# A change to a kernel

A Trainium2 kernel in raw Bass. Each change is traced through the code before it is run; then its result is given, and at the end why.

## The inputs

From the reference program:

~~~python
D_MODEL = 1024
BATCH = 1
SEQ = 256
DEPTH = 2
BRANCH_W = 512
N_BRANCH = 3
CONV_K = 3
POOL_WINDOWS = (2, 4, 8, 16)
N_POOL_GROUPS = 4
POOL_GROUP_W = BRANCH_W // N_POOL_GROUPS
N_HEADS = 8
N_KV_HEADS = 2
HEAD_DIM = 64
KV_W = N_KV_HEADS * HEAD_DIM
WINDOW = 128
BLOCK = 128
ROPE_THETA = 10000.0
NEG_INF = -1e30
D_FF = 3584
N_EXPERTS = 8
TOP_K = 2
D_FF_EXPERT = 1792
PLE_DIM = 256
EPS = 1e-6
OFF_CONV_C = BRANCH_W
OFF_CONV_U = 2 * BRANCH_W
OFF_POOL = 3 * BRANCH_W
OFF_Q = OFF_POOL + BRANCH_W
OFF_K = OFF_Q + N_HEADS * HEAD_DIM
OFF_V = OFF_K + KV_W
OFF_GATE = OFF_V + KV_W
D_IN = OFF_GATE + N_BRANCH * D_MODEL
kernel_name = 'hybrid_conv_pool_swa_moe_trunk'
_drawn_inputs = setup_inputs
def setup_inputs(seed: int = 0) -> dict:
    key = jax.random.key(seed)
    ks = jax.random.split(key, 24)
    def nrm(k, shape, scale):
        return jax.random.normal(k, shape, jnp.float32) * scale
    def gain(k, shape):
        return 1.0 + 0.01 * jax.random.normal(k, shape, jnp.float32)
    n_dense = (DEPTH + 1) // 2
    n_moe = DEPTH // 2
    return {
        'x': nrm(ks[0], (BATCH, SEQ, D_MODEL), 1.0),
        'p': nrm(ks[1], (DEPTH, BATCH, SEQ, PLE_DIM), 1.0),
        'positions': jnp.broadcast_to(jnp.arange(SEQ, dtype=jnp.int32), (BATCH, SEQ)),
        'norm_mix_g': gain(ks[2], (DEPTH, D_MODEL)),
        'w_in': nrm(ks[3], (DEPTH, D_MODEL, D_IN), D_MODEL ** -0.5),
        'conv_w': nrm(ks[4], (DEPTH, CONV_K, BRANCH_W), CONV_K ** -0.5),
        'pool_w': nrm(ks[5], (DEPTH, N_POOL_GROUPS, POOL_GROUP_W, POOL_GROUP_W), POOL_GROUP_W ** -0.5),
        'pool_scale': 1.0 + 0.1 * jax.random.normal(ks[6], (DEPTH, BRANCH_W), jnp.float32),
        'attn_sinks': nrm(ks[7], (DEPTH, N_HEADS), 1.0),
        'w_branch': nrm(ks[8], (DEPTH, N_BRANCH, BRANCH_W, D_MODEL), BRANCH_W ** -0.5),
        'w_out': nrm(ks[9], (DEPTH, D_MODEL, D_MODEL), D_MODEL ** -0.5),
        'norm_ffn_g': gain(ks[10], (DEPTH, D_MODEL)),
        'ffn_w_gu': nrm(ks[11], (n_dense, D_MODEL, 2 * D_FF), D_MODEL ** -0.5),
        'ffn_w_down': nrm(ks[12], (n_dense, D_FF, D_MODEL), D_FF ** -0.5),
        'moe_router': nrm(ks[13], (n_moe, D_MODEL, N_EXPERTS), D_MODEL ** -0.5),
        'moe_w_gu': nrm(ks[14], (n_moe, N_EXPERTS, D_MODEL, 2 * D_FF_EXPERT), D_MODEL ** -0.5),
        'moe_w_down': nrm(ks[15], (n_moe, N_EXPERTS, D_FF_EXPERT, D_MODEL), D_FF_EXPERT ** -0.5),
        'norm_ple_g': gain(ks[16], (DEPTH, D_MODEL)),
        'ple_w_proj': nrm(ks[17], (DEPTH, PLE_DIM, D_MODEL), PLE_DIM ** -0.5),
        'ple_w_gate': nrm(ks[18], (DEPTH, D_MODEL, D_MODEL), D_MODEL ** -0.5),
        'final_norm_g': gain(ks[19], (D_MODEL,)),
    }
def setup_inputs(seed=0):
    import zlib
    import numpy as np
    out = dict(_drawn_inputs(seed))
    spreads = {}
    factors = {'norm_mix_g': 2.716,
     'attn_sinks': 19.205,
     'norm_ffn_g': 13.046,
     'norm_ple_g': 200.0,
     'final_norm_g': 182.558,
     'p': 3.937,
     'ple_w_proj': 3.944,
     'ple_w_gate': 5.795}
    for name, (base, spread) in spreads.items():
        noise = np.random.default_rng([zlib.crc32(name.encode()), seed]).standard_normal(out[name].shape)
        drawn = base * np.exp(spread * noise) if base else spread * noise
        out[name] = __import__('jax').numpy.asarray(drawn.astype(out[name].dtype))
    for name, factor in factors.items():
        out[name] = (out[name] * factor).astype(out[name].dtype)
    return out
~~~

## The kernel

This version passes the check below. Parts that the changes do not touch are left out, as marked.

~~~python
from contextlib import ExitStack
import numpy as np
import concourse.bass as bass
from concourse import mybir
F32 = mybir.dt.float32
F32R = mybir.dt.float32r
I32 = mybir.dt.int32
U32 = mybir.dt.uint32
ALU = mybir.AluOpType
ACT = mybir.ActivationFunctionType
AX = mybir.AxisListType
P = 128
D = 1024
SEQ = 256
NB = SEQ // P
KD = D // P
DEPTH = 2
BW = 512
CH = BW // P
HEADS, KV_HEADS, HD = 8, 2, 64
HALF = HD // 2
D_FF = 3584
EXPERTS = 8
D_FFE = 1792
PLE = 256
EPS = 1e-6
NEG = -1e30
OFF_POOL, OFF_Q, OFF_K, OFF_GATE = 1536, 2048, 2560, 2816
RAW, SPLIT = 7, 3
TILE = 2048
BODY_F = 7
BODY_TILES = 3 * BODY_F
MIX, ATT, ATT_OUT = 2, 1, 11
OUT_BANKS = (2, 0)
PROJ_BANKS = [(0, 2), (2, 0)]
SCATTER_BANKS = (0, 2)
T_CHAN = 3
T_GATE = T_CHAN + 8
T_OUT = T_GATE + 18
FFN_BODIES = [D_FF // (256 * BODY_F), EXPERTS]
T_FFN = [T_OUT + 4, T_OUT + 5]
T_PROJ = [T_FFN[0] + BODY_TILES * FFN_BODIES[0], T_OUT + 4]
T_PLE = [T_PROJ[0] + 1, T_FFN[1] + BODY_TILES * FFN_BODIES[1]]
LAYER_T0 = [0, T_PLE[0] + 4]
N_TILES = LAYER_T0[1] + T_PLE[1] + 4
def swiglu_blocks(moe, kind, f):
    if moe:
        return (0,) if kind == "" else ()
    if f:
        return (0, 1) if kind == "" else ()
    return {"a": (), "b": (0,), "": (1,)}[kind]
# ... lines 52 to 70 left out
    if not moe:
        s.append(("turn", "", BODY_F - 1))
    s.append(("tile", "d", BODY_F - 1))
    s.append(("close", "", 0))
    return s
def turn_order(n):
    if n % 4 == 1:
        return [(b, half) for half in range(2) for b in range(NB)]
    return [(b, half) for b in range(NB) for half in range(2)]
def turn_bank(n, blk, half):
    return (6 + blk, OUT_BANKS[blk])[half] if n == 2 else (6, 4)[half] + blk
def trunk(nc, x, p, positions, norm_mix_g, w_in, conv_w, pool_w, pool_scale, attn_sinks, w_branch,
          w_out, norm_ffn_g, ffn_w_gu, ffn_w_down, moe_router, moe_w_gu, moe_w_down, norm_ple_g,
          ple_w_proj, ple_w_gate, final_norm_g, inv_freq, out):
    ctx = ExitStack()
    with ctx:
        def sb(name, shape, dt=F32):
            return ctx.enter_context(nc.sbuf_tensor(name, shape, dt))
        def sem(name):
            return ctx.enter_context(nc.semaphore(name))
        raw = sb("raw", [P, RAW, TILE])
        split = sb("split", [P, SPLIT, 2, TILE], F32R)
        X = sb("X", [P, NB, D])
        Y = sb("Y", [P, NB, D])
        M = sb("M", [P, NB, D])
        g_row = sb("g_row", [P, D])
# ... lines 97 to 117 left out
        ones = sb("ones", [P, P])
# ... lines 119 to 121 left out
        pos_i = sb("pos_i", [P, NB], I32)
        pos_f = sb("pos_f", [P, NB])
        freq = sb("freq", [P, HALF])
        ang = sb("ang", [P, 2, NB, HALF])
# ... lines 126 to 128 left out
        ms = sb("ms", [P, NB, 2])
        rstd = sb("rstd", [P, 2])
        power = sb("power", [P, 1])
# ... lines 132 to 148 left out
        G = sb("G", [P, NB, P], F32R)
        GT = sb("GT", [P, SEQ], F32R)
        w_slot = sb("w_slot", [P, 1])
        q_rot = Y[:, 0, :].rearrange("p (b n) -> p b n", b=NB)
        p_sb = upool[:, 0:NB, 16:]
# ... lines 154 to 168 left out
        ps = ctx.enter_context(nc.psum_tensor("ps", [P, 8, 512], F32))
        landed = [sem(f"landed{i}") for i in range(RAW)]
        hi_ready, lo_ready, tile_used = sem("hi_ready"), sem("lo_ready"), sem("tile_used")
        consts = sem("consts")
        cstep = sem("cstep")
        x_in = [sem(f"x_in{b}") for b in range(NB)]
        pos_in, small_in, g_in = sem("pos_in"), sem("small_in"), sem("g_in")
        g_first = sem("g_first")
        p_in = [sem(f"p_in{l}") for l in range(DEPTH)]
        dve_step = sem("dve_step")
        rope_ang, rope_ready = sem("rope_ang"), sem("rope_ready")
        ms_plus = sem("ms_plus")
        ms_ready, rstd_ready, y_ready = sem("ms_ready"), sem("rstd_ready"), sem("y_ready")
        turned, hT_hi, hT_lo = sem("turned"), sem("hT_hi"), sem("hT_lo")
        p_turned, pT_hi, pT_lo = sem("p_turned"), sem("pT_hi"), sem("pT_lo")
# ... lines 184 to 224 left out
        STREAMS = {1: (landed, hi_ready, lo_ready, tile_used),
                   2: (landed2, hi_ready2, lo_ready2, tile_used2)}
        def slot(t, s, n):
            return split[:, t % SPLIT, s, :].rearrange("p (k n) -> p k n", n=n)
        def raw_slot(t, n):
            return raw[:, t % RAW, :].rearrange("p (k n) -> p k n", n=n)
        def wait_product(eng, b, last, signal, n, t, i=0, per=0, stream=1):
            if b == last:
                eng.wait_ge(STREAMS[stream][3], t + 1 + i * per)
            else:
                eng.wait_ge(signal, n)
        def wait_half(eng, b, nh, signal, n0, t, i=0, per=0):
            if (b, nh) == (NB - 1, 1):
                eng.wait_ge(tile_used, t + 1 + i * per)
            else:
                eng.wait_ge(signal, n0 + 2 * b + nh + 1)
        def cols(nh):
            return slice(nh * 512, (nh + 1) * 512)
        def scores_of(u):
            return sc[:, :] if u % 3 == 2 else tmp[:, u % 3 * 512:(u % 3 + 1) * 512]
        def halves(a):
            return a.rearrange("p (h n) -> p h n", h=2)
        def two_banks(b0):
            return ps[:, b0:b0 + 2, :]
        block = ctx.enter_context(nc.Block())
        @block.sync
        def _(sp):
            def fetch(t, parts, i=0, per=0, stream=1):
                land, _, lo, _ = STREAMS[stream]
                if t >= RAW:
                    sp.wait_ge(lo, t - RAW + 1 + i * per)
                for dst, src in parts:
                    sp.dma_start(dst, src).then_inc(land[t % RAW], 32 // len(parts))
            def rows(w, k0, nk, c0, n):
                return w[k0 * P:(k0 + nk) * P, c0:c0 + n].rearrange("(k p) n -> p k n", p=P)
            def ffn(stream, t0, w_gu, w_down, d_ff, f0, i=0):
# ... lines 261 to 277 left out
            def experts(stream, t0):
                with sp.Fori(0, EXPERTS) as e:
                    gu = moe_w_gu[0, bass.ds(e, 1)].rearrange("e k n -> (e k) n")
                    dn = moe_w_down[0, bass.ds(e, 1)].rearrange("e k n -> (e k) n")
                    ffn(stream, t0, gu, dn, D_FFE, 0, e)
            for b in range(NB):
                sp.dma_start(X[:, b, :], x[0, b * P:(b + 1) * P, :]).then_inc(x_in[b], 16)
            for l in range(DEPTH):
                t = LAYER_T0[l]
                w = w_in[l]
                for i in range(2):
                    fetch(t + i, [(raw_slot(t + i, 512), rows(w, 4 * i, 4, OFF_Q, 512))])
                fetch(t + 2, [(raw_slot(t + 2, 256), rows(w, 0, KD, OFF_K, 256))])
                for j, c0 in enumerate((512, 768, 1024, 1280, 0, 256, OFF_POOL, OFF_POOL + 256)):
                    u = t + T_CHAN + j
                    fetch(u, [(raw_slot(u, 256), rows(w, 0, KD, c0, 256))])
                for r in range(3):
                    for nh in range(2):
                        u = t + T_GATE + 3 * (2 * r + nh)
# ... lines 297 to 308 left out
                if l:
                    experts(1, t + T_FFN[1])
                    sp.wait_ge(routed, 1)
                    more = sp.value_load(more_i[0:1, 0:1], min_val=0, max_val=1)
                    with sp.If(more > 0):
                        sp.wait_ge(lo_ready, u)
                        for land in landed2:
                            sp.sem_inc(land, 32 * (BODY_TILES // RAW))
                        experts(2, BODY_TILES)
                        sp.wait_ge(lo_ready2, (EXPERTS + 1) * BODY_TILES)
                for i in range(4):
                    fetch(u + i, [(raw_slot(u + i, D), rows(ple_w_gate[l], 2 * i, 2, 0, D))])
            for b in range(NB):
                for nh in range(2):
                    sp.wait_ge(y_ready, 2 * (6 * NB + b) + nh + 1)
                    sp.dma_start(out[0, b * P:(b + 1) * P, cols(nh)], Y[:, b, cols(nh)]).then_inc(stored, 16)
            sp.wait_ge(stored, 2 * 16 * NB)
        gains = [norm_mix_g[0:1, :], norm_ffn_g[0:1, :], norm_ple_g[0:1, :],
                 norm_mix_g[1:2, :], norm_ffn_g[1:2, :], norm_ple_g[1:2, :],
                 final_norm_g.rearrange("(a n) -> a n", a=1)]
        def on_all(row):
            return row.broadcast_to([P, row.shape[-1]])
        @block.gpsimd
        def _(pool):
            pool.memset(power[:, :], -0.5).then_inc(consts, 1)
            pool.memset(ident[:, :], 0.0).then_inc(cstep, 1)
            pool.memset(below[:, :], 1.0).then_inc(cstep, 1)
            pool.memset(mask[:, :], 0.0).then_inc(cstep, 1)
            pool.memset(ones[:, :], 1.0).then_inc(consts, 1)
            pool.memset(upool[:, :, 0:16], 0.0).then_inc(consts, 1)
            pool.memset(wsum[:, :, 0:16], 0.0).then_inc(consts, 1)
            pool.memset(kT[:, :, :, :], 0.0).then_inc(consts, 1)
            pool.iota(slot_row[:, :], pattern=[[1, P]], base=0, channel_multiplier=0,
                      allow_small_or_imprecise_dtypes=True).then_inc(consts, 1)
            pool.wait_ge(cstep, 3)
            pool.affine_select(out=ident[:, :], in_=ident[:, :], compare_op=ALU.not_equal, fill=1.0,
                               base=0, pattern=[[-1, P]], channel_multiplier=1).then_inc(consts, 1)
            pool.affine_select(out=below[:, :], in_=below[:, :], compare_op=ALU.is_gt, fill=0.0,
                               base=0, pattern=[[1, P]], channel_multiplier=-1).then_inc(consts, 1)
            pool.affine_select(out=mask[:, :], in_=mask[:, :], compare_op=ALU.is_gt, fill=NEG,
                               base=0, pattern=[[1, SEQ]], channel_multiplier=-1).then_inc(cstep, 1)
            pool.wait_ge(cstep, 4)
            pool.affine_select(out=mask[:, :], in_=mask[:, :], compare_op=ALU.is_ge, fill=NEG,
                               base=P, pattern=[[-1, SEQ]], channel_multiplier=1).then_inc(consts, 1)
            pool.wait_ge(consts, 9)
            def layer_loads(l):
                if l:
                    pool.wait_ge(mixed_done, l)
                    pool.wait_ge(pool_lo, 2 * l)
                    pool.wait_ge(conv_lo, 2 * l)
                    pool.wait_ge(probs, 6 * l)
                pool.dma_start(poolw_sb[:, :, :], pool_w[l].rearrange("g c d -> c g d")).then_inc(small_in, 16)
                for k in range(3):
                    pool.dma_start(convw_sb[:, :, k], conv_w[l, k].rearrange("(c p) -> p c", p=P),
                                   allow_slow_non_contiguous=True
                                   ).then_inc(small_in, 16)
                pool.dma_start(pscale_sb[:, :], pool_scale[l].rearrange("(c p) -> p c", p=P),
                               allow_slow_non_contiguous=True
                               ).then_inc(small_in, 16)
                pool.dma_start(sinks_sb[:, :], on_all(attn_sinks[l:l + 1, :])).then_inc(small_in, 16)
            def rms(n):
                for b in range(NB):
                    pool.wait_ge(ms_ready, 2 * (NB * n + b + 1))
                    pool.tensor_scalar(rstd[:, b:b + 1], ms[:, b, 0:1], ms[:, b, 1:2], EPS, ALU.add, ALU.add
                                       ).then_inc(ms_plus, 1)
                    pool.wait_ge(ms_plus, NB * n + b + 1)
                    pool.tensor_tensor(rstd[:, b:b + 1], rstd[:, b:b + 1], power[:, :], ALU.pow
                                       ).then_inc(rstd_ready, 1)
                if n == 0:
                    layer_loads(0)
                    pool.dma_start(router_sb[:, :, :],
                                   moe_router[0].rearrange("(k p) e -> p k e", p=P)).then_inc(small_in, 16)
                if n + 1 < len(gains):
                    pool.wait_ge(y_ready, 2 * NB * (n + 1))
                    pool.dma_start(g_row[:, :], on_all(gains[n + 1])).then_inc(g_in, 16)
            done = [0]
            def chain(ins):
                done[0] += 1
                ins.then_inc(pool_step, 1)
                pool.wait_ge(pool_step, done[0])
# ... lines 389 to 407 left out
            for l in range(DEPTH):
                for n in range(3):
# ... lines 410 to 416 left out
                    if l == 0 and n == 1:
                        layer_loads(1)
                        pool.wait_ge(pooled_ready, CH)
                        pool.dma_start(p_sb, p[1, 0].rearrange("(b p) n -> p b n", p=P)).then_inc(p_in[1], 16)
            rms(6)
        @block.scalar
        def _(act):
            def split_hi(t, i=0, per=0, stream=1):
                land, hi, _, used = STREAMS[stream]
                visits = BODY_TILES // RAW if per else 0
                act.wait_ge(land[t % RAW], 32 * (t // RAW + 1) + i * (32 * visits))
                if t >= SPLIT:
                    act.wait_ge(used, t - SPLIT + 1 + i * per)
                act.activation(split[:, t % SPLIT, 0, :], raw[:, t % RAW, :], ACT.Copy).then_inc(hi, 1)
            def turn_hi(n, places=None):
                for at, (b, half) in enumerate(turn_order(n)):
                    if places is None or at in places:
                        act.wait_ge(turned, 4 * n + at + 1)
                        act.activation(hT[:, 0, 4 * half:4 * half + 4, b * P:(b + 1) * P],
                                       ps[:, turn_bank(n, b, half), :].rearrange("p (k n) -> p k n", k=4),
                                       ACT.Copy).then_inc(hT_hi, 1)
            def mean_square(b, nh, ready, count):
                act.wait_ge(ready, count)
                act.activation(Y[:, b, cols(nh)], X[:, b, cols(nh)], ACT.Square, scale=D ** -0.5,
                               accum_out=ms[:, b, nh:nh + 1]).then_inc(ms_ready, 1)
            def yn_hi_of(b):
                act.wait_ge(y_ready, 2 * (NB * 4 + b + 1))
                act.activation(yn[:, 0, b], Y[:, b, :], ACT.Copy).then_inc(yn_hi, 1)
            def proj_out_of(l, b):
                wait_half(act, b, 1, proj_done, 3 * l, LAYER_T0[l] + T_PROJ[l])
                act.activation(halves(M[:, b, :]), two_banks(PROJ_BANKS[l][b]), ACT.Copy
                               ).then_inc(proj_out, 1)
            def p_hi(l, bank):
                act.wait_ge(p_turned, l + 1)
                act.activation(pT[:, 0], ps[:, bank, :].rearrange("p (k n) -> p k n", k=2), ACT.Copy
                               ).then_inc(pT_hi, 1)
            def softmax_exp(l, u):
                nh, n = (4, P) if u < 2 else (2, SEQ)
                h0 = 4 * u if u < 2 else 2 * (u - 2)
                act.wait_ge(masked, 6 * l + u + 1)
                for h in range(nh):
                    s = scores_of(u)[:, h * n:(h + 1) * n]
                    act.activation(s, s, ACT.Exp, bias=nmx[:, u % 2, h:h + 1],
                                   accum_out=den[:, u % 2, h:h + 1])
                act.activation(esk[:, u % 2, 0:nh], esk[:, u % 2, 0:nh], ACT.Exp).then_inc(exped, 1)
            def body(s, nb, moe, t0, i, last_split):
                stream = 2 if s == 2 else 1
                aT = aT_moe if moe else aT_dense
                j = 0
                for step, kind, f in body_schedule(moe):
                    if step == "swiglu" or (step == "tile" and kind == "b"):
                        for b in swiglu_blocks(moe, kind, f):
                            wait_product(act, b, nb - 1, gu_done, f + 1 + i * BODY_F,
                                         t0 + (3 * f if f else 1), i, BODY_TILES, stream)
                            bank = 4 + (f % 2 if moe else b)
                            act.activation(sg[:, b, 0:256], ps[:, bank, 0:256], ACT.Silu
                                           ).then_inc(silu_ready[s], 1)
                    if step == "tile":
                        if j + 2 < BODY_TILES + last_split:
                            split_hi(t0 + j + 2, i, BODY_TILES, stream)
                        j += 1
                    elif step == "turn":
                        act.wait_ge(a_turned[s], f + 1 + i * BODY_F)
                        act.activation(aT[:, f % 2, 0], ps[:, 6 + f % 2, 0:nb * SEQ].rearrange(
                            "p (k n) -> p k n", k=2), ACT.Copy).then_inc(aT_hi[s], 1)
                    elif step == "route":
                        act.wait_ge(route_done[s], 1 + i)
                        act.activation(GT[:, :], ps[:, 2, 0:SEQ], ACT.Copy).then_inc(gT_ready[s], 1)
                    elif step == "gather":
                        gather_hi(s, 2 + i * 2)
                    elif step == "close" and moe:
                        act.wait_ge(ws_ready[s], 1 + i)
                        for nh in range(2):
                            if nh:
                                act.wait_ge(STREAMS[stream][3], t0 + BODY_TILES + i * BODY_TILES)
                            else:
                                act.wait_ge(half_down[s], 1 + i)
                            act.activation(ye[:, 0, nh * 512:(nh + 1) * 512], ps[:, nh, :], ACT.Copy,
                                           scale=w_slot[:, 0:1]).then_inc(ye_hi[s], 1)
            def gather_hi(s, n):
                for half in range(2):
                    act.wait_ge(gathered[s], n + half + 1)
                    act.activation(xe[:, 0, 4 * half:4 * half + 4, :],
                                   ps[:, 2 + half, :].rearrange("p (k n) -> p k n", k=4), ACT.Copy
                                   ).then_inc(xe_hi[s], 1)
            def experts(s, t0):
                gather_hi(s, 0)
                if s == 2:
                    act.wait_ge(tile_used, LAYER_T0[1] + T_PLE[1])
                    act.sem_inc(hi_ready2, BODY_TILES)
                    for t in range(2):
                        split_hi(BODY_TILES + t, stream=2)
                with act.Fori(0, EXPERTS - 1) as e:
                    body(s, 1, True, t0, e, 2)
                body(s, 1, True, t0, EXPERTS - 1, 0)
            act.dma_start(pos_i[:, :], positions[0].rearrange("(b p) -> p b", p=P),
                          allow_slow_non_contiguous=True).then_inc(pos_in, 16)
            act.dma_start(freq[:, :], on_all(inv_freq)).then_inc(pos_in, 16)
            act.dma_start(g_row[:, :], on_all(gains[0])).then_inc(g_first, 16)
            act.dma_start(p_sb, p[0, 0].rearrange("(b p) n -> p b n", p=P)).then_inc(p_in[0], 16)
            for b in range(NB):
                for nh in range(2):
                    mean_square(b, nh, x_in[b], 16)
            split_hi(0)
            turn_hi(0)
            split_hi(1)
            act.wait_ge(rope_ang, 1)
            act.activation(sin2[:, :, 1, :], ang[:, 0], ACT.Sin).then_inc(rope_ready, 1)
            act.activation(sin2[:, :, 0, :], ang[:, 0], ACT.Sin, scale=-1.0).then_inc(rope_ready, 1)
            act.activation(cos1[:, :, :], ang[:, 1], ACT.Sin).then_inc(rope_ready, 1)
            for l in range(DEPTH):
                t0 = LAYER_T0[l]
# ... lines 529 to 532 left out
                for b in range(NB):
                    wait_product(act, b, NB - 1, kv_done, l + 1, t0 + 2)
                    act.activation(v_sb[:, b, :], ps[:, 2 + b, P:2 * P], ACT.Copy).then_inc(v_ready, 1)
                for j in range(8):
                    split_hi(t0 + T_CHAN + j + 2)
# ... lines 538 to 656 left out
        def _(dve):
            done = [0]
            def chain(ins):
                done[0] += 1
                ins.then_inc(dve_step, 1)
                dve.wait_ge(dve_step, done[0])
            def split_lo(t, i=0, per=0, stream=1):
                _, hi, lo, _ = STREAMS[stream]
                dve.wait_ge(hi, t + 1 + i * per)
                dve.tensor_tensor(split[:, t % SPLIT, 1, :], raw[:, t % RAW, :],
                                  split[:, t % SPLIT, 0, :].bitcast(F32), ALU.subtract).then_inc(lo, 1)
            def norm(n, b):
                if n:
                    dve.wait_ge(g_in, 16 * n)
                else:
                    dve.wait_ge(g_first, 16)
                dve.wait_ge(rstd_ready, NB * n + b + 1)
                for nh in range(2):
                    dve.scalar_tensor_tensor(out=Y[:, b, cols(nh)], in0=X[:, b, cols(nh)],
                                             scalar=rstd[:, b:b + 1], in1=g_row[:, cols(nh)],
                                             op0=ALU.mult, op1=ALU.mult).then_inc(y_ready, 1)
            def turn_lo(n, places=None):
                for at, (b, half) in enumerate(turn_order(n)):
                    if places is None or at in places:
                        dve.wait_ge(hT_hi, 4 * n + at + 1)
                        ks = slice(4 * half, 4 * half + 4)
                        dve.tensor_tensor(hT[:, 1, ks, b * P:(b + 1) * P],
                                          ps[:, turn_bank(n, b, half), :].rearrange("p (k n) -> p k n", k=4),
                                          hT[:, 0, ks, b * P:(b + 1) * P].bitcast(F32), ALU.subtract
                                          ).then_inc(hT_lo, 1)
            def yn_lo_of(b):
                dve.wait_ge(yn_hi, b + 1)
                dve.tensor_tensor(yn[:, 1, b], Y[:, b, :], yn[:, 0, b].bitcast(F32), ALU.subtract
                                  ).then_inc(yn_lo, 1)
            def p_lo(l, bank):
                dve.wait_ge(pT_hi, l + 1)
                dve.tensor_tensor(pT[:, 1], ps[:, bank, :].rearrange("p (k n) -> p k n", k=2),
                                  pT[:, 0].bitcast(F32), ALU.subtract).then_inc(pT_lo, 1)
            def add_half_to_x(b, nh, bank, signal):
                dve.tensor_tensor(X[:, b, cols(nh)], ps[:, bank, :], X[:, b, cols(nh)], ALU.add
                                  ).then_inc(signal, 1)
            def add_to_x(b, b0, signal):
                dve.tensor_tensor(halves(X[:, b, :]), two_banks(b0), halves(X[:, b, :]), ALU.add
                                  ).then_inc(signal, 1)
# ... lines 701 to 717 left out
            def take_probs(l, u):
                dve.wait_ge(pr_turned, 6 * l + u + 1)
                dve.tensor_copy(prT[:, :, :], ps[:, 7, :].rearrange("p (c n) -> p c n", c=4)
                                ).then_inc(prT_ready, 1)
# ... lines 722 to 738 left out
            def scale_probs(l, u):
                nh = 4 if u < 2 else 2
                dve.wait_ge(exped, 6 * l + u + 1)
                chain(dve.tensor_tensor(rden[:, 0:nh], den[:, u % 2, 0:nh], esk[:, u % 2, 0:nh], ALU.add))
                chain(dve.reciprocal(rden[:, 0:nh], rden[:, 0:nh]))
                s3 = scores_of(u).rearrange("p (h n) -> p h n", h=nh)
                for h in range(nh):
                    ins = dve.tensor_scalar(s3[:, h, :], s3[:, h, :], rden[:, h:h + 1], None, ALU.mult)
                ins.then_inc(probs, 1)
            def build_g(s, col, signal):
                for b in range(NB):
                    ins = dve.tensor_scalar(G[:, b, :], slot_row[:, :], rank[:, b, bass.ds(col, 1)], None,
                                            ALU.is_equal)
                ins.then_inc(signal, 1)
            def gather_lo(s, n):
                for half in range(2):
                    dve.wait_ge(xe_hi[s], n + half + 1)
                    ks = slice(4 * half, 4 * half + 4)
                    dve.tensor_tensor(xe[:, 1, ks, :], ps[:, 2 + half, :].rearrange("p (k n) -> p k n", k=4),
                                      xe[:, 0, ks, :].bitcast(F32), ALU.subtract).then_inc(xe_lo[s], 1)
            def body(s, nb, moe, t0, i, last_split):
                stream = 2 if s == 2 else 1
                aT = aT_moe if moe else aT_dense
                j = 0
                for step, kind, f in body_schedule(moe):
                    if step == "swiglu" or (step == "tile" and kind == "b"):
                        for b in swiglu_blocks(moe, kind, f):
                            dve.wait_ge(silu_ready[s], nb * f + b + 1 + i * (nb * BODY_F))
                            bank = 4 + (f % 2 if moe else b)
                            dve.tensor_tensor(tmp[:, b * 256:(b + 1) * 256], ps[:, bank, 256:512],
                                              sg[:, b, 0:256], ALU.mult).then_inc(act_ready[s], 1)
                    if step == "tile":
                        if j + 2 < BODY_TILES + last_split:
                            split_lo(t0 + j + 2, i, BODY_TILES, stream)
                        j += 1
                    elif step == "turn":
                        dve.wait_ge(aT_hi[s], f + 1 + i * BODY_F)
                        dve.tensor_tensor(aT[:, f % 2, 1], ps[:, 6 + f % 2, 0:nb * SEQ].rearrange(
                            "p (k n) -> p k n", k=2), aT[:, f % 2, 0].bitcast(F32), ALU.subtract
                            ).then_inc(aT_lo[s], 1)
                    elif step == "scatter":
                        dve.wait_ge(scattered[s], f + 1 + i * NB)
                        add_to_x(f, SCATTER_BANKS[f], x_ffn[s])
                    elif step == "route":
                        dve.wait_ge(gT_ready[s], 2 + i)
                        dve.tensor_copy(w_slot[:, :], ps[:, 2, SEQ:SEQ + 1]).then_inc(ws_ready[s], 1)
                        build_g(s, i + 1 + (EXPERTS if s == 2 else 0), g_ready[s])
                    elif step == "gather":
                        gather_lo(s, 2 + i * 2)
                    elif step == "close" and moe:
                        for nh in range(2):
                            dve.wait_ge(ye_hi[s], nh + 1 + i * 2)
                            cols = slice(nh * 512, (nh + 1) * 512)
                            dve.scalar_tensor_tensor(out=ye[:, 1, cols], in0=ps[:, nh, :],
                                                     scalar=w_slot[:, 0:1], in1=ye[:, 0, cols].bitcast(F32),
                                                     op0=ALU.mult, op1=ALU.subtract).then_inc(ye_lo[s], 1)
                    elif step == "close":
                        for b in range(nb):
                            for nh in range(2):
                                wait_half(dve, b, nh, down_done, 3 * i, t0 + BODY_TILES - 1, i, BODY_TILES)
                                add_half_to_x(b, nh, 2 * b + nh, x_ffn[s])
# ... lines 800 to 816 left out
            PI = float(np.pi)
            def parts(value, bits, count):
                got = []
                for _ in range(count):
                    e = int(np.floor(np.log2(abs(value))))
                    q = 2.0 ** (e - bits + 1)
                    got.append(float(np.floor(value / q) * q))
                    value -= got[-1]
                return got
            dve.wait_ge(pos_in, 32)
            chain(dve.tensor_copy(pos_f[:, :], pos_i[:, :]))
            for b in range(NB):
                ins = dve.tensor_scalar(ang[:, 0, b, :], freq[:, :], pos_f[:, b:b + 1], None, ALU.mult)
            chain(ins)
            def take_off(period, bits, count):
                chain(dve.tensor_scalar(turns[:, 0], ang[:, 0], 1.0 / period, 12582912.0, ALU.mult, ALU.add))
                chain(dve.tensor_scalar(turns[:, 0], turns[:, 0], -12582912.0, None, ALU.add))
                for part in parts(period, bits, count):
                    chain(dve.scalar_tensor_tensor(out=ang[:, 0], in0=turns[:, 0], scalar=-part, in1=ang[:, 0],
                                                   op0=ALU.mult, op1=ALU.add))
            take_off(4096 * 2 * PI, 7, 6)
            for b in range(NB):
                norm(0, b)
            turn_lo(0, (0, 1))
            split_lo(0)
            turn_lo(0, (2, 3))
            take_off(2 * PI, 11, 4)
            chain(dve.tensor_scalar(ang[:, 1], ang[:, 0], PI / 2, None, ALU.add))
            chain(dve.tensor_scalar(turns[:, 1], ang[:, 1], PI, -2 * PI, ALU.is_gt, ALU.mult))
            chain(dve.tensor_tensor(ang[:, 1], ang[:, 1], turns[:, 1], ALU.add))
            dve.tensor_scalar(ang[:, :, :, :], ang[:, :, :, :], 3.1415925, -3.1415925, ALU.min, ALU.max
                              ).then_inc(rope_ang, 1)
            dve.wait_ge(consts, 9)
            chain(dve.tensor_scalar(rcount[:, :], slot_row[:, 0:16], 1.0, None, ALU.add))
            dve.reciprocal(rcount[:, :], rcount[:, :]).then_inc(rcount_ready, 1)
            split_lo(1)
            for l in range(DEPTH):
                t0 = LAYER_T0[l]
                split_lo(t0 + 2)
                if l == 0:
                    p_lo(0, 4)
                split_lo(t0 + 3)
# ... lines 859 to 871 left out
                for j in range(8):
                    split_lo(t0 + T_CHAN + j + 2)
                    cs = slice(2 * (j % 2), 2 * (j % 2) + 2)
                    if j in (2, 3):
                        dve.wait_ge(tile_used, t0 + T_CHAN + j + 1)
                        dve.wait_ge(c_copied, 2 * l + j - 1)
                        dve.tensor_tensor(vpad[:, cs, 2:], ps[:, 4 + j, :].rearrange(
                            "p (c n) -> p c n", c=2), c_sb[:, cs, :], ALU.mult).then_inc(conv_v, 1)
                    if j in (4, 5):
                        dve.wait_ge(small_in, 16 + 96 * (l + 1))
# ... lines 882 to 892 left out
                        dve.tensor_tensor(ctmp, ps[:, j - 2, :].rearrange("p (c n) -> p c n", c=2), cacc,
                                          ALU.mult).then_inc(conv_y, 1)
                        dve.wait_ge(conv_hi, 2 * l + j - 3)
                        dve.tensor_tensor(brv[:, 1, cs, :], ctmp, brv[:, 0, cs, :].bitcast(F32),
                                          ALU.subtract).then_inc(conv_lo, 1)
                    if j == 5:
                        dve.wait_ge(qk_turned, 3 * l + 3)
# ... lines 900 to 1057 left out
        def _(pe):
            def product(dst, lh, rh, start, stop):
                pe.matmul(dst, lh[0], rh[0], start=start, stop=False)
                pe.matmul(dst, lh[0], rh[1], start=False, stop=False)
                return pe.matmul(dst, lh[1], rh[0], start=False, stop=stop)
            def pair(buf, *index):
                return [buf[(slice(None), s) + index] for s in range(2)]
            def tile_pair(t, n, k, cols):
                return [slot(t, s, n)[:, k, cols] for s in range(2)]
            def turn(n, src, ready, places=None):
                for at, (b, half) in enumerate(turn_order(n)):
                    if places is None or at in places:
                        pe.wait_ge(*ready(b, half))
                        for k in range(4):
                            ins = pe.transpose(ps[:, turn_bank(n, b, half), k * P:(k + 1) * P],
                                               src[:, b, (4 * half + k) * P:(4 * half + k + 1) * P],
                                               ident[:, :])
                        ins.then_inc(turned, 1)
            def y_of(n):
                return lambda b, half: (y_ready, 2 * (NB * n + b) + half + 1)
            def turn_p(l, bank):
                pe.wait_ge(p_in[l], 16)
                for k in range(2):
                    for b in range(NB):
                        ins = pe.transpose(ps[:, bank, k * SEQ + b * P:k * SEQ + (b + 1) * P],
                                           p_sb[:, b, k * P:(k + 1) * P], ident[:, :])
                ins.then_inc(p_turned, 1)
            def tokens(b):
                return slice(b * P, (b + 1) * P)
# ... lines 1087 to 1118 left out
            def att_turn(l, u):
                pe.wait_ge(probs, 6 * l + u + 1)
                if u:
                    pe.wait_ge(prT_ready, 6 * l + u)
                for i in range(4):
                    ins = pe.transpose(ps[:, 7, i * P:(i + 1) * P], scores_of(u)[:, i * P:(i + 1) * P],
                                       ident[:, :])
                ins.then_inc(pr_turned, 1)
# ... lines 1127 to 1161 left out
            def turn_chunk(s, nb, f, i):
                pe.wait_ge(act_ready[s], nb * (f + 1) + i * (nb * BODY_F))
                for k in range(2):
                    for b in range(nb):
                        ins = pe.transpose(ps[:, 6 + f % 2, (k * nb + b) * P:(k * nb + b + 1) * P],
                                           tmp[:, b * 256 + k * P:b * 256 + (k + 1) * P], ident[:, :])
                ins.then_inc(a_turned[s], 1)
# ... lines 1169 to 1243 left out
            def scatter(s, b, halves=(0, 1)):
                bank = SCATTER_BANKS[b]
                for nh in halves:
                    for k in range(2):
                        ins = pe.matmul(ps[:, bank + nh, :], GT[:, tokens(b)], ye[:, k, nh * 512:(nh + 1) * 512],
                                        start=k == 0, stop=k == 1)
                ins.then_inc(scattered[s], 1)
            def gather(s):
                for k in range(KD):
                    for m, (b, part) in enumerate(((0, 0), (0, 1), (1, 0), (1, 1))):
                        ins = pe.matmul(ps[:, 2 + k // 4, k % 4 * P:(k % 4 + 1) * P],
                                        yn[:, part, b, k * P:(k + 1) * P], G[:, b, :],
                                        start=m == 0, stop=m == 3)
                    if k % 4 == 3:
                        ins.then_inc(gathered[s], 1)
            def logits(b):
                pe.wait_ge(hT_lo, 24 + 2 * (b + 1))
                for k in range(KD):
                    for s in range(2):
                        ins = pe.matmul(ps[:, 6, b * 2 * EXPERTS:(b + 1) * 2 * EXPERTS],
                                        hT[:, s, k, tokens(b)],
                                        router_split[:, k].rearrange("p s e -> p (s e)"),
                                        start=k + s == 0, stop=k + s == KD)
                ins.then_inc(logit_done, 1)
# ... lines 1268 to 1280 left out
            def proj_part(b, nh):
                t = LAYER_T0[1] + T_PROJ[1]
                if b + nh == 0:
                    pe.wait_ge(lo_ready, t + 1)
                if nh == 0:
                    pe.wait_ge(x_out, 4 + 2 * (b + 1))
                for k in range(2):
                    ins = product(ps[:, PROJ_BANKS[1][b] + nh, :], pair(pT, k, tokens(b)),
                                  tile_pair(t, D, k, slice(nh * 512, (nh + 1) * 512)), k == 0, k == 1)
                ins.then_inc(tile_used if b and nh else proj_done, 1)
            pe.wait_ge(consts, 9)
            turn(0, Y, y_of(0))
            for l in range(DEPTH):
                t0 = LAYER_T0[l]
                for b, i in ((0, 0), (0, 1), (1, 0), (1, 1)) if l else ((0, 0), (1, 0), (0, 1), (1, 1)):
                    if l and (b, i) == (1, 0):
                        turn(4 * l, Y, y_of(3 * l), (2, 3))
                    pe.wait_ge(hT_lo, 16 * l + 2 * b + i + 1)
                    if b == 0:
                        pe.wait_ge(lo_ready, t0 + i + 1)
                    for k in range(4):
                        ins = product(ps[:, b, :], pair(hT, 4 * i + k, tokens(b)),
                                      tile_pair(t0 + i, 512, k, slice(0, 512)), i + k == 0, i == 1 and k == 3)
                    if b == NB - 1:
                        ins.then_inc(tile_used, 1)
                    elif i == 1:
                        ins.then_inc(q_done, 1)
                if l == 0:
                    turn_p(0, 4)
                t = t0 + 2
                pe.wait_ge(lo_ready, t + 1)
                for b in range(NB):
                    for k in range(KD):
# ... lines 1314 to 1320 left out
                for j, bank in enumerate((4, 5, 6, 7, 2, 3, 4, 5)):
                    t = t0 + T_CHAN + j
                    pe.wait_ge(lo_ready, t + 1)
                    if j == 4:
                        pe.wait_ge(rot_ready, 4 * (l + 1))
# ... lines 1326 to 1349 left out
                for c in range(6):
                    r, nh = c // 2, c % 2
                    for step in range(3):
                        t = t0 + T_GATE + 3 * c + step
                        at = 3 * c + step
                        pe.wait_ge(lo_ready, t + 1)
                        if step < 2:
                            for b in range(NB):
# ... lines 1358 to 1442 left out
_INS = ["x", "p", "positions", "norm_mix_g", "w_in", "conv_w", "pool_w", "pool_scale", "attn_sinks",
        "w_branch", "w_out", "norm_ffn_g", "ffn_w_gu", "ffn_w_down", "moe_router", "moe_w_gu",
        "moe_w_down", "norm_ple_g", "ple_w_proj", "ple_w_gate", "final_norm_g"]
def kernel(**inputs):
# ... lines 1447 to 1452 left out
    args = [nc.dram_tensor(f"{n}_dram", a.shape, mybir.dt.from_np(a.dtype), kind="ExternalInput").ap()
            for n, a in arrays.items()]
    out = nc.dram_tensor("out_dram", (1, SEQ, D), F32, kind="ExternalOutput").ap()
# ... lines 1456 to 1459 left out
~~~

## The check

Each version is built for the chip and then run in the instruction-level simulator with its race detector on. The run must end, and the outputs must be finite and agree with the reference within bounds. A version can fail by a data race, a semaphore race, a deadlock, NaN or inf, wrong values, a read of memory that it has not written, or a refusal by the build. The simulator fills memory that was never written with NaN and refuses most reads of bytes that still belong to an earlier tile.

## Change 1, to the kernel above

~~~diff
--- before.py
+++ after.py
@@ -35,6 +35,7 @@
 PROJ_BANKS = [(0, 2), (2, 0)]
 SCATTER_BANKS = (0, 2)
 T_CHAN = 3
+PIECES = 4
 T_GATE = T_CHAN + 8
 T_OUT = T_GATE + 18
 FFN_BODIES = [D_FF // (256 * BODY_F), EXPERTS]
@@ -74,7 +75,7 @@
     s.append(("close", "", 0))
     return s
 def turn_order(n):
-    if n % 4 == 1:
+    if n % 4 == 1 or n == 0:
         return [(b, half) for half in range(2) for b in range(NB)]
     return [(b, half) for b in range(NB) for half in range(2)]
 def turn_bank(n, blk, half):
@@ -174,6 +175,9 @@
         x_in = [sem(f"x_in{b}") for b in range(NB)]
         pos_in, small_in, g_in = sem("pos_in"), sem("small_in"), sem("g_in")
         g_first = sem("g_first")
+        g_spread = sem("g_spread")
+        first_in = [sem(f"first_in{k}") for k in range(PIECES - 1)]
+        first_hi, first_lo = sem("first_hi"), sem("first_lo")
         p_in = [sem(f"p_in{l}") for l in range(DEPTH)]
         dve_step = sem("dve_step")
         rope_ang, rope_ready = sem("rope_ang"), sem("rope_ready")
@@ -285,8 +289,14 @@
             for l in range(DEPTH):
                 t = LAYER_T0[l]
                 w = w_in[l]
-                for i in range(2):
+                if l == 0:
+                    for k in range(PIECES):
+                        land = (first_in[k], 16) if k < PIECES - 1 else (landed[0], 32)
+                        sp.dma_start(raw_slot(0, 512)[:, k, :], rows(w, k, 1, OFF_Q, 512)[:, 0, :]).then_inc(*land)
+                for i in range(1 - l, 2):
                     fetch(t + i, [(raw_slot(t + i, 512), rows(w, 4 * i, 4, OFF_Q, 512))])
+                if l == 0:
+                    sp.dma_start(p_sb, p[0, 0].rearrange("(b p) n -> p b n", p=P)).then_inc(p_in[0], 16)
                 fetch(t + 2, [(raw_slot(t + 2, 256), rows(w, 0, KD, OFF_K, 256))])
                 for j, c0 in enumerate((512, 768, 1024, 1280, 0, 256, OFF_POOL, OFF_POOL + 256)):
                     u = t + T_CHAN + j
@@ -330,11 +340,11 @@
             return row.broadcast_to([P, row.shape[-1]])
         @block.gpsimd
         def _(pool):
+            pool.memset(ones[:, :], 1.0).then_inc(consts, 1)
             pool.memset(power[:, :], -0.5).then_inc(consts, 1)
             pool.memset(ident[:, :], 0.0).then_inc(cstep, 1)
             pool.memset(below[:, :], 1.0).then_inc(cstep, 1)
             pool.memset(mask[:, :], 0.0).then_inc(cstep, 1)
-            pool.memset(ones[:, :], 1.0).then_inc(consts, 1)
             pool.memset(upool[:, :, 0:16], 0.0).then_inc(consts, 1)
             pool.memset(wsum[:, :, 0:16], 0.0).then_inc(consts, 1)
             pool.memset(kT[:, :, :, :], 0.0).then_inc(consts, 1)
@@ -369,12 +379,18 @@
             def rms(n):
                 for b in range(NB):
                     pool.wait_ge(ms_ready, 2 * (NB * n + b + 1))
+                    if n == 0:
+                        pool.scalar_tensor_tensor(out=rstd[:, b:b + 1], in0=ms[:, b, 0:1], scalar=EPS,
+                                                  in1=power[:, :], op0=ALU.add, op1=ALU.pow
+                                                  ).then_inc(rstd_ready, 1)
+                        continue
                     pool.tensor_scalar(rstd[:, b:b + 1], ms[:, b, 0:1], ms[:, b, 1:2], EPS, ALU.add, ALU.add
                                        ).then_inc(ms_plus, 1)
-                    pool.wait_ge(ms_plus, NB * n + b + 1)
+                    pool.wait_ge(ms_plus, NB * (n - 1) + b + 1)
                     pool.tensor_tensor(rstd[:, b:b + 1], rstd[:, b:b + 1], power[:, :], ALU.pow
                                        ).then_inc(rstd_ready, 1)
                 if n == 0:
+                    pool.wait_ge(y_ready, 2 * NB)
                     layer_loads(0)
                     pool.dma_start(router_sb[:, :, :],
                                    moe_router[0].rearrange("(k p) e -> p k e", p=P)).then_inc(small_in, 16)
@@ -509,16 +525,29 @@
                 with act.Fori(0, EXPERTS - 1) as e:
                     body(s, 1, True, t0, e, 2)
                 body(s, 1, True, t0, EXPERTS - 1, 0)
+            act.dma_start(g_row[0:1, :], gains[0]).then_inc(g_first, 16)
             act.dma_start(pos_i[:, :], positions[0].rearrange("(b p) -> p b", p=P),
                           allow_slow_non_contiguous=True).then_inc(pos_in, 16)
             act.dma_start(freq[:, :], on_all(inv_freq)).then_inc(pos_in, 16)
-            act.dma_start(g_row[:, :], on_all(gains[0])).then_inc(g_first, 16)
-            act.dma_start(p_sb, p[0, 0].rearrange("(b p) n -> p b n", p=P)).then_inc(p_in[0], 16)
+            def piece_hi(k):
+                if k < PIECES - 1:
+                    act.wait_ge(first_in[k], 16)
+                else:
+                    act.wait_ge(landed[0], 32)
+                cs = slice(k * 512, (k + 1) * 512)
+                act.activation(split[:, 0, 0, cs], raw[:, 0, cs], ACT.Copy
+                               ).then_inc(first_hi if k < PIECES - 1 else hi_ready, 1)
             for b in range(NB):
-                for nh in range(2):
-                    mean_square(b, nh, x_in[b], 16)
-            split_hi(0)
-            turn_hi(0)
+                act.wait_ge(x_in[b], 16)
+                act.activation(Y[:, b, :], X[:, b, :], ACT.Square, scale=D ** -0.5,
+                               accum_out=ms[:, b, 0:1]).then_inc(ms_ready, 2)
+            piece_hi(0)
+            turn_hi(0, (0,))
+            piece_hi(1)
+            turn_hi(0, (1,))
+            piece_hi(2)
+            piece_hi(3)
+            turn_hi(0, (2, 3))
             split_hi(1)
             act.wait_ge(rope_ang, 1)
             act.activation(sin2[:, :, 1, :], ang[:, 0], ACT.Sin).then_inc(rope_ready, 1)
@@ -666,10 +695,7 @@
                 dve.tensor_tensor(split[:, t % SPLIT, 1, :], raw[:, t % RAW, :],
                                   split[:, t % SPLIT, 0, :].bitcast(F32), ALU.subtract).then_inc(lo, 1)
             def norm(n, b):
-                if n:
-                    dve.wait_ge(g_in, 16 * n)
-                else:
-                    dve.wait_ge(g_first, 16)
+                dve.wait_ge(g_in, 16 * n)
                 dve.wait_ge(rstd_ready, NB * n + b + 1)
                 for nh in range(2):
                     dve.scalar_tensor_tensor(out=Y[:, b, cols(nh)], in0=X[:, b, cols(nh)],
@@ -823,23 +849,44 @@
                     got.append(float(np.floor(value / q) * q))
                     value -= got[-1]
                 return got
-            dve.wait_ge(pos_in, 32)
-            chain(dve.tensor_copy(pos_f[:, :], pos_i[:, :]))
-            for b in range(NB):
-                ins = dve.tensor_scalar(ang[:, 0, b, :], freq[:, :], pos_f[:, b:b + 1], None, ALU.mult)
-            chain(ins)
             def take_off(period, bits, count):
                 chain(dve.tensor_scalar(turns[:, 0], ang[:, 0], 1.0 / period, 12582912.0, ALU.mult, ALU.add))
                 chain(dve.tensor_scalar(turns[:, 0], turns[:, 0], -12582912.0, None, ALU.add))
                 for part in parts(period, bits, count):
                     chain(dve.scalar_tensor_tensor(out=ang[:, 0], in0=turns[:, 0], scalar=-part, in1=ang[:, 0],
                                                    op0=ALU.mult, op1=ALU.add))
+            def first_norm(b, nh):
+                dve.wait_ge(g_spread, 2)
+                dve.wait_ge(rstd_ready, b + 1)
+                dve.scalar_tensor_tensor(out=Y[:, b, cols(nh)], in0=X[:, b, cols(nh)],
+                                         scalar=rstd[:, b:b + 1], in1=ps[:, 2 + nh, :],
+                                         op0=ALU.mult, op1=ALU.mult).then_inc(y_ready, 1)
+            def piece_lo(k):
+                if k < PIECES - 1:
+                    dve.wait_ge(first_hi, k + 1)
+                else:
+                    dve.wait_ge(hi_ready, 1)
+                cs = slice(k * 512, (k + 1) * 512)
+                dve.tensor_tensor(split[:, 0, 1, cs], raw[:, 0, cs], split[:, 0, 0, cs].bitcast(F32),
+                                  ALU.subtract).then_inc(first_lo if k < PIECES - 1 else lo_ready, 1)
+            first_norm(0, 0)
+            first_norm(1, 0)
+            piece_lo(0)
+            turn_lo(0, (0,))
+            piece_lo(1)
+            turn_lo(0, (1,))
+            piece_lo(2)
+            first_norm(0, 1)
+            first_norm(1, 1)
+            piece_lo(3)
+            turn_lo(0, (2, 3))
+            split_lo(1)
+            dve.wait_ge(pos_in, 32)
+            chain(dve.tensor_copy(pos_f[:, :], pos_i[:, :]))
+            for b in range(NB):
+                ins = dve.tensor_scalar(ang[:, 0, b, :], freq[:, :], pos_f[:, b:b + 1], None, ALU.mult)
+            chain(ins)
             take_off(4096 * 2 * PI, 7, 6)
-            for b in range(NB):
-                norm(0, b)
-            turn_lo(0, (0, 1))
-            split_lo(0)
-            turn_lo(0, (2, 3))
             take_off(2 * PI, 11, 4)
             chain(dve.tensor_scalar(ang[:, 1], ang[:, 0], PI / 2, None, ALU.add))
             chain(dve.tensor_scalar(turns[:, 1], ang[:, 1], PI, -2 * PI, ALU.is_gt, ALU.mult))
@@ -849,7 +896,6 @@
             dve.wait_ge(consts, 9)
             chain(dve.tensor_scalar(rcount[:, :], slot_row[:, 0:16], 1.0, None, ALU.add))
             dve.reciprocal(rcount[:, :], rcount[:, :]).then_inc(rcount_ready, 1)
-            split_lo(1)
             for l in range(DEPTH):
                 t0 = LAYER_T0[l]
                 split_lo(t0 + 2)
@@ -1288,17 +1334,28 @@
                     ins = product(ps[:, PROJ_BANKS[1][b] + nh, :], pair(pT, k, tokens(b)),
                                   tile_pair(t, D, k, slice(nh * 512, (nh + 1) * 512)), k == 0, k == 1)
                 ins.then_inc(tile_used if b and nh else proj_done, 1)
+            pe.wait_ge(consts, 1)
+            pe.wait_ge(g_first, 16)
+            for nh in range(2):
+                pe.matmul(ps[:, 2 + nh, :], ones[0:1, :], g_row[0:1, cols(nh)], start=True, stop=True
+                          ).then_inc(g_spread, 1)
             pe.wait_ge(consts, 9)
-            turn(0, Y, y_of(0))
+            def first_of(b, half):
+                return (y_ready, 2 * half + b + 1)
+            turn(0, Y, first_of, (0, 1))
             for l in range(DEPTH):
                 t0 = LAYER_T0[l]
                 for b, i in ((0, 0), (0, 1), (1, 0), (1, 1)) if l else ((0, 0), (1, 0), (0, 1), (1, 1)):
                     if l and (b, i) == (1, 0):
                         turn(4 * l, Y, y_of(3 * l), (2, 3))
-                    pe.wait_ge(hT_lo, 16 * l + 2 * b + i + 1)
-                    if b == 0:
+                    if l == 0 and (b, i) == (1, 0):
+                        turn(0, Y, first_of, (2, 3))
+                    pe.wait_ge(hT_lo, 16 * l + 2 * b + i + 1 if l else 2 * i + b + 1)
+                    if b == 0 and (l or i):
                         pe.wait_ge(lo_ready, t0 + i + 1)
                     for k in range(4):
+                        if l + b + i == 0:
+                            pe.wait_ge(*((first_lo, k + 1) if k < PIECES - 1 else (lo_ready, 1)))
                         ins = product(ps[:, b, :], pair(hT, 4 * i + k, tokens(b)),
                                       tile_pair(t0 + i, 512, k, slice(0, 512)), i + k == 0, i == 1 and k == 3)
                     if b == NB - 1:
~~~

### Trace

1. The diff, hunk by hunk.
- `PIECES = 4`; `turn_order(0)` becomes half-major.
- New semaphores `g_spread`, `first_in[0..2]`, `first_hi`, `first_lo`.
- SP: tile 0 is loaded in four DMAs into `raw` slot 0; the `p_sb` load moves to SP.
- Pool: the `ones` memset moves first. `rms(0)` is one `scalar_tensor_tensor`, later `ms_plus` waits shift by NB, and `layer_loads(0)` waits on `y_ready`.
- ACT: `g_row[0:1]` load, one Square per block with `ms_ready` +2, and `piece_hi` mixed with `turn_hi`.
- DVE: `norm` loses its n=0 branch; `first_norm` and `piece_lo` are added; the rope work moves behind `split_lo(1)`.
- PE: two matmuls into banks 2 and 3; turns of n=0 are split in two; `hT_lo` and tile 0 waits change.

2. Tile 0 landing. `rows(w, k, 1, OFF_Q, 512)[:, 0, :]` is [128, 512], and so is `raw_slot(0, 512)[:, k, :]`. Pieces 0 to 2 give 16 to their own `first_in[k]`, and piece 3 gives 32 to `landed[0]`. Does the later count hold? Tile 7 expects 32*(7//7+1) = 64, which is 32 from piece 3 plus 32 from `fetch(7)`. `range(1 - l, 2)` gives tile 1 alone for layer 0 and both for layer 1. Each piece is waited on by its own full count, so no DMA order is assumed.

3. Reuse of raw slot 0. `fetch(7)` waits `lo_ready` 1, given by `piece_lo(3)`, the last of four DVE pieces. The Trainium skill calls VectorE's queue strict FIFO, so pieces 0 to 2 precede it. The ACT reads come before too, because each `piece_lo` waits `first_hi` k+1, or `hi_ready` 1 for piece 3. Split slot 0 is rewritten by `split_hi(3)`, which waits `tile_used` 1, given by the i=0, b=1 product. That closes both buffers.

4. The counters. ACT: `hi_ready` is 1 after piece 3, then 2 after `split_hi(1)`. DVE: `lo_ready` is 1 after piece 3, then 2 after `split_lo(1)`. `first_hi` and `first_lo` end at 3. PE at (0,0) waits `first_lo` 1, 2, 3 and then `lo_ready` 1 for k = 0..3; at (0,1) it waits `lo_ready` 2. All agree.

5. Gain broadcast. ACT's DMA writes row 0 of `g_row`, and PE waits `g_first` 16. `ones[0:1, :]` is [1,128] and the moving operand is [1,512], so each output is [128,512] fp32, one bank. Who fills `ones`? Its memset is now the first increment of `consts`, with `power` second. Could `power`'s increment satisfy `consts` 1 first? Both are Pool instructions in one queue and each completes when all eight cores are done, so `ones` counts first. The skill's warning about consecutive Pool instructions concerns skipping the producer's semaphore wait; PE does wait.

6. Banks 2 and 3. `first_norm` waits `g_spread` 2, then reads `ps[:, 2 + nh, :]` as its only PSUM tensor; X and `rstd` are in SBUF, which is legal. The next PE writer of 2 and 3 is the kv product, behind `lo_ready` 3 from `split_lo(2)`, later on DVE than all four `first_norm` calls. In between, PE writes banks 6, 7, 0, 1, 4, 5, by `turn_bank(0, ...)` and `ps[:, b, :]`. No collision arises there. `turn_p(0, 4)` overwrites bank 4 after the (1,1) product waited `hT_lo` 4, hence after both readers of banks 4 and 5.

7. Rewrite of `g_row`. Pool's load of gain 1 waits `y_ready` 4. Each `y_ready` increment follows `g_spread` 2, hence both matmul reads. `norm` is now called for n of 1 and above, with `g_in` at 16n.

8. rms(0). ACT writes all of `ms[:, b, 0:1]` from 1024 columns and adds 2 to `ms_ready`; Pool waits 2, then 4. The op is (ms + EPS) pow power, which is the wanted -0.5 power. `ms[:, b, 1]` is unwritten at n=0; is it read? Only by the `tensor_scalar` that `continue` skips. From n=1, `ms_plus` starts at 0, and `NB * (n - 1) + b + 1` gives 1, 2, then 3, 4: exact. `power` is covered by Pool's own `consts` 9. Is a `scalar_tensor_tensor` legal on Pool? All operands are [128,1] in SBUF, with no PSUM; the Trainium skill does not say whether this op builds on GpSimd. This residue stays open.

9. Y. The Square scribbles on `Y[:, b, :]` before `ms_ready`, then `rstd_ready`, then `first_norm` overwrites it: ordered. DVE call order is (0,0), (1,0), (0,1), (1,1), giving `y_ready` 1..4. `first_of` gives 2*half + b + 1 = 1, 2, 3, 4. Equal.

10. Turns. `turn_order(0)` is (0,0), (1,0), (0,1), (1,1) for PE, ACT and DVE alike. `turned`, `hT_hi` and `hT_lo` run 1..4. PE product (b,i) waits 2i+b+1: (0,0) 1, (1,0) 2, (0,1) 3, (1,1) 4. The layer 1 expression is unchanged.

11. Is there a cycle? PE: broadcast, turns 0 and 1, product (0,0) ending on `lo_ready` 1, turns 2 and 3, then the rest. DVE reaches `piece_lo(3)` after `turn_lo(0, (1,))`, which needs turn 1 only, and two `first_norm` calls needing `g_spread` and `rstd`. ACT's `piece_hi(3)` stands before `turn_hi(0, (2, 3))`, so it does not need turns 2 and 3. Then turns 2 and 3 have `y_ready` 4 available, ACT copies, DVE subtracts, and `split_hi(1)` releases `split_lo(1)`. ACT next waits `rope_ang`, produced by DVE after `split_lo(1)`. No ring forms.

12. Pool before `layer_loads(0)` waits `y_ready` 4, which depends on `consts` 9 and `rstd_ready` 2, both already issued. `small_in` still totals 96 + 16 for layer 0, matching `16 + 96 * (l + 1)`.

13. `p_sb` on SP. `upool[:, 0:NB, 16:]` is disjoint from the memset of `upool[:, :, 0:16]`, and `turn_p` waits `p_in[0]` 16. SP gives that count once. Rope still waits `pos_in` 32 before reading `pos_i` and `freq`. The declaration of `turns` is in left-out lines and carries no verdict.

14. Weighing. No printed line gives a race, a cycle or a wrong value. The riskiest access is DVE's read of banks 2 and 3 before kv reuses them, closed by `dve.wait_ge(g_spread, 2)` and PE's `pe.wait_ge(lo_ready, t + 1)`. The Pool `scalar_tensor_tensor` is the remaining build risk. The version is expected to pass.

Verdict before the run: it passes the check (chance of passing: 85 in 100).

### Result

The version was refused by the build.

~~~text
ValueError: I-1015: Engine Pool is invalid for TensorScalarPtr instruction. Must be DVE. A scalar_tensor_tensor runs only on the Vector engine (DVE), and the compiler refuses the program. Use nc.vector.scalar_tensor_tensor
  line 1513, in kernel: trunk(nc, *args, out)
  line 341, in trunk: @block.gpsimd
  line 432, in _: rms(3 * l + n)
  line 383, in rms: pool.scalar_tensor_tensor(out=rstd[:, b:b + 1], in0=ms[:, b, 0:1], scalar=EPS,
~~~

## Trying a fix

The build refuses `pool.scalar_tensor_tensor` in `rms`: Pool is invalid for that instruction, which must run on DVE. Frame line 383 is the call, 432 is `rms(3 * l + n)`, and 341 is the Pool block. Change 1 introduced it by fusing the addition of EPS and the power for n=0. Step 8 asked whether the op was legal on Pool and left it open. No other printed Pool line uses this op. A repair must form ms + EPS and then the power with instructions that Pool accepts, with a wait between them because the second reads `rstd`. Keeping both on Pool preserves the full-row Square and the DVE order. Two additions at n=0 also give `ms_plus` NB more increments, so its wait must return to `NB * n + b + 1`. Column 1 of `ms` is unwritten then and must stay unread.

~~~diff
--- before.py
+++ after.py
@@ -381,11 +381,10 @@
                     pool.wait_ge(ms_ready, 2 * (NB * n + b + 1))
                     if n == 0:
-                        pool.scalar_tensor_tensor(out=rstd[:, b:b + 1], in0=ms[:, b, 0:1], scalar=EPS,
-                                                  in1=power[:, :], op0=ALU.add, op1=ALU.pow
-                                                  ).then_inc(rstd_ready, 1)
-                        continue
-                    pool.tensor_scalar(rstd[:, b:b + 1], ms[:, b, 0:1], ms[:, b, 1:2], EPS, ALU.add, ALU.add
-                                       ).then_inc(ms_plus, 1)
-                    pool.wait_ge(ms_plus, NB * (n - 1) + b + 1)
+                        pool.tensor_scalar(rstd[:, b:b + 1], ms[:, b, 0:1], EPS, None, ALU.add
+                                           ).then_inc(ms_plus, 1)
+                    else:
+                        pool.tensor_scalar(rstd[:, b:b + 1], ms[:, b, 0:1], ms[:, b, 1:2], EPS, ALU.add, ALU.add
+                                           ).then_inc(ms_plus, 1)
+                    pool.wait_ge(ms_plus, NB * n + b + 1)
                     pool.tensor_tensor(rstd[:, b:b + 1], rstd[:, b:b + 1], power[:, :], ALU.pow
                                        ).then_inc(rstd_ready, 1)
~~~

Pool then issues only `tensor_scalar` and the `tensor_tensor` power that the passing kernel already used. `ms_plus` reaches 1 and 2 at n=0, then 3 and 4 at n=1, matching the restored wait, and `rstd_ready` still gains one per block. The addition with one immediate is a new form on Pool but a common one. The refusal may have hidden a later fault, which is the main remaining risk. Chance of passing: 84 in 100.

The patched version passed the check.

The run confirms that Pool accepts the two operations and that the `ms_plus` counts agree; the patched version was not run on a chip. The patch cures the fault for the check. It gives up only the fusion at n=0: the sum and the power are again two instructions with a wait between them, while the full-row Square and the rest of the change stay. No run tested the restored wait alone. The repair did not have to stay on Pool, as "instructions that Pool accepts" suggests: for `Rsqrt` the ScalarE page gives VectorE's reciprocal followed by a `Sqrt` ACTIVATE. The message itself names `nc.vector.scalar_tensor_tensor`, but that form was not tried, and nothing here shows that it takes `ALU.pow`.

## Why change 1 failed

The deciding rule comes from the build: an engine must have the instruction, whatever its operands, and `scalar_tensor_tensor` belongs to the Vector engine alone. Before the change `rms` kept within that rule, with a `tensor_scalar` for the sum and a `tensor_tensor` for the power, both on Pool. Shapes, memory and semaphore counts play no part in the refusal.

On a chip. The build refuses this version, so no program exists and nothing reaches a chip.

The trace in hindsight. Step 8 reached the place and ended with "This residue stays open." Step 14 then set it down as "the remaining build risk" and still forecast a pass. The step checked operand shapes and memory ("All operands are [128,1] in SBUF") but did not settle whether the engine has the instruction.

The printed code gave a warning, though no proof. Every other printed `scalar_tensor_tensor` is called on `dve`. The old `rms` is no evidence either way: it adds two `ms` columns and `EPS` before the power, three operations, one more than a single `scalar_tensor_tensor` holds.

Step 3 says that ACT's reads of raw slot 0 precede the reload because each `piece_lo` waits on the matching hi signal; that recounts correctly. The `y_ready`, `hT_lo` and `first_lo` sequences recount correctly too, and the patched version keeps those lines. Step 8's `ms_plus` count was right for the failing version, where n=0 skipped it.

To carry over. When a change gives an engine an instruction that the kernel did not issue there before, by fusing two operations or by moving one, check that the engine accepts that very instruction: the message here says `scalar_tensor_tensor` must be on DVE, while `tensor_scalar` and `tensor_tensor` on `pool` pass.
